# A change to a kernel

A Trainium2 kernel in raw Bass. Each change is traced through the code before it is run; then its result is given, and at the end why.

## The inputs

From the reference program:

~~~python
D_MODEL = 1024
BATCH = 1
SEQ = 1024
DEPTH = 2
RET_HEADS = 4
RET_DK = 128
RET_DV = 256
RET_CHUNK = 128
RET_QK_W = RET_HEADS * RET_DK
RET_V_W = RET_HEADS * RET_DV
DN_HEADS = 8
DN_DK = 128
DN_DV = 128
DN_CHUNK = 64
DN_QK_W = DN_HEADS * DN_DK
DN_V_W = DN_HEADS * DN_DV
CONV_K = 4
CONV_W = 2 * DN_QK_W + DN_V_W
ROPE_BASE = 10000.0
EPS = 1e-6
SPLITS = (RET_QK_W, RET_QK_W, RET_V_W, RET_V_W,
          DN_QK_W, DN_QK_W, DN_V_W, DN_V_W, DN_HEADS, DN_HEADS,
          D_MODEL, D_MODEL)
IN_W = sum(SPLITS)
kernel_name = "hybrid_retention_gated_deltanet_parallel"
_drawn_inputs = setup_inputs
def setup_inputs(seed: int = 0) -> dict:
    key = jax.random.key(seed)
    ks = jax.random.split(key, 12)
    f32 = jnp.float32
    x = jax.random.normal(ks[0], (BATCH, SEQ, D_MODEL), f32)
    norm_gain = 1.0 + 0.02 * jax.random.normal(ks[1], (DEPTH, D_MODEL), f32)
    w_in = jax.random.normal(ks[2], (DEPTH, D_MODEL, IN_W), f32) * D_MODEL ** -0.5
    conv_w = jax.random.normal(ks[3], (DEPTH, CONV_K, CONV_W), f32) * CONV_K ** -0.5
    a_log = jnp.log(jax.random.uniform(ks[4], (DEPTH, DN_HEADS), f32, 1.0, 16.0))
    dt = jnp.exp(jax.random.uniform(ks[5], (DEPTH, DN_HEADS), f32, np.log(1e-3), np.log(1e-1)))
    dt_bias = dt + jnp.log(-jnp.expm1(-dt))
    dn_norm_gain = 1.0 + 0.02 * jax.random.normal(ks[6], (DEPTH, DN_DV), f32)
    w_up_ret = jax.random.normal(ks[7], (DEPTH, RET_V_W, D_MODEL), f32) * RET_V_W ** -0.5
    w_up_dn = jax.random.normal(ks[8], (DEPTH, DN_V_W, D_MODEL), f32) * DN_V_W ** -0.5
    w_out = jax.random.normal(ks[9], (DEPTH, D_MODEL, D_MODEL), f32) * D_MODEL ** -0.5
    final_gain = 1.0 + 0.02 * jax.random.normal(ks[10], (D_MODEL,), f32)
    return {"x": x, "norm_gain": norm_gain, "w_in": w_in, "conv_w": conv_w, "a_log": a_log,
            "dt_bias": dt_bias, "dn_norm_gain": dn_norm_gain, "w_up_ret": w_up_ret,
            "w_up_dn": w_up_dn, "w_out": w_out, "final_gain": final_gain}
def setup_inputs(seed=0):
    import zlib
    import numpy as np
    out = dict(_drawn_inputs(seed))
    spreads = {}
    factors = {'dn_norm_gain': 6.295, 'final_gain': 2.92}
    for name, (base, spread) in spreads.items():
        noise = np.random.default_rng([zlib.crc32(name.encode()), seed]).standard_normal(out[name].shape)
        drawn = base * np.exp(spread * noise) if base else spread * noise
        out[name] = __import__('jax').numpy.asarray(drawn.astype(out[name].dtype))
    for name, factor in factors.items():
        out[name] = (out[name] * factor).astype(out[name].dtype)
    return out
~~~

## The kernel

This version passes the check below. Parts that the changes do not touch are left out, as marked.

~~~python
from contextlib import ExitStack
import numpy as np
import concourse.bass as bass
from concourse import mybir
F32 = mybir.dt.float32
F32R = mybir.dt.float32r
ALU = mybir.AluOpType
ACT = mybir.ActivationFunctionType
P = 128
D_MODEL, SEQ, DEPTH = 1024, 1024, 2
KT = D_MODEL // P
HALF = 512
NHALF = SEQ // HALF
CPH = HALF // P
NCH = SEQ // P
RH, RDV = 4, 256
DH = 8
DK = 128
# ... lines 19 to 24 left out
BASE = 16
NB = P // BASE
LEVELS = [16, 32, 64]
NLV = len(LEVELS)
LVW = P // 2
# ... lines 30 to 36 left out
C_ID, C_UP, C_NT, C_NL, C_BD, C_ONE, C_LV = 0, P, 2 * P, 3 * P, 4 * P, 5 * P, 6 * P
C_E = C_LV + (NLV - 1) * LVW
C_ALL = C_E + BASE
# ... lines 40 to 46 left out
        self.sem, self.per = handle, per
    def after(self, t, k):
        return t * self.per + (self.per + k)
def constants():
# ... lines 51 to 54 left out
    for s in LEVELS[:-1]:
        level = (row // (2 * s) == col // (2 * s)) & (row % (2 * s) < s) & (col % (2 * s) >= s)
        parts.append(level.reshape(P, P // (2 * s), 2, s)[:, :, 1, :].reshape(P, LVW))
    parts.append(row % BASE == col[:, 0:BASE])
    masks = np.concatenate([np.asarray(p, np.float32) for p in parts], 1)
    half = DK // 2
    inv = np.power(np.float32(10000.0), -np.arange(half, dtype=np.float32) / np.float32(half)).astype(np.float32)
# ... lines 62 to 68 left out
        ret[h, :, P:2 * P] = np.exp((col + 1.0) * lg)
        ret[h, :, 2 * P] = np.exp((P - 1 - i) * lg) * DK ** -0.5
        ret[h, :, 2 * P + 1] = np.exp(P * lg)
    return {"masks": masks, "rope": rope.reshape(P, 2 * SEQ), "ret": ret.astype(np.float32)}
# ... lines 73 to 80 stand in the diff
        for c in range(CPH):
            at(3 * c, "ks", c)
            at(3 * c + 1, "xu", c)
# ... lines 84 to 118 stand in the diff
    out, pieces = [], 0
    def spread(n):
        nonlocal waiting
        silus = []
        while waiting and n > 0:
            x = waiting.pop(0)
# ... lines 125 to 135 stand in the diff
            if pieces % (2 * KT) == 0:
                waiting.insert(0, ("split", pieces // (2 * KT)))
            out.append(("fill", 1))
            pieces += 1
            if pieces % KT == 0:
                i = pieces // KT - 1
                what, b = blocks[i // 2], i % 2
                out.append(("evac", i // 2, what, b))
                if what in "KQV":
# ... lines 145 to 154 stand in the diff
def build(nc, x, norm_gain, w_in, conv_w, a_log, dt_bias, dn_gain, w_up_ret, w_up_dn, w_out, final_gain,
          masks, rope, ret, out):
    ctx = ExitStack()
    with ctx:
        def sb(name, shape, dt=F32):
            return ctx.enter_context(nc.sbuf_tensor(name, shape, dt))
        def signal(name, per):
            s = Signal(ctx.enter_context(nc.semaphore(name)), per)
            signals.append(s)
# ... lines 164 to 172 left out
        mk = sb("mk", [P, C_ALL])
# ... lines 174 to 182 left out
        def lower(ap, i):
            return ap.rearrange("p (g w s) -> p g w s", w=2, s=LEVELS[i])[:, :, 1, :]
        def bcast4(ap):
            return ap.unsqueeze(1).to_broadcast([P, CPH, P])
        place = {"at": 0}
        def plan(at=0):
            place["at"] = at
        o_all = nc.alloc_sbuf_tensor_at("o_all", [P, KT, SEQ], F32, offset=arena_at + 4 * O_ALL_AT)
        def ar(name, shape, dt=F32):
            n = int(np.prod(shape[1:]))
            a = place["at"]
            place["at"] = a + n
            assert place["at"] <= ARENA, (name, place)
            if dt is F32:
                v = arena[:, a:a + n]
                if len(shape) == 3:
                    v = v.rearrange("p (a b) -> p a b", a=shape[1])
                if len(shape) == 4:
                    v = v.rearrange("p (a b c) -> p a b c", a=shape[1], b=shape[2])
                return v
            return nc.alloc_sbuf_tensor_at(name, shape, dt, offset=arena_at + 4 * a)
# ... lines 204 to 207 left out
        kqv = ar("kqv", [P, 3, SEQ])
        gate_t = ar("gate_t", [P, 2, HALF])
        sq = ar("sq", [P, HALF])
        sz = ar("sz", [P, SEQ])
        osq = sq
# ... lines 213 to 219 stand in the diff
        vv = ar("vv", [P, CPH, LVW])
        xs, xm = vv[:, 0, :].rearrange("p (c i) -> p c i", c=CPH), vv[:, 1, :].rearrange("p (c i) -> p c i", c=CPH)
        uu = ar("uu", [P, P])
        vn = ar("vn", [P, 2, P])
        state = ar("state", [P, 2, P])
        ky = ar("ky", [P, 6, CPH])
        nse, egl, qe = (ar(n, [P, 2, CPH]) for n in ("nse", "egl", "qe"))
# ... lines 227 to 277 left out
        dense_ps = ctx.enter_context(nc.psum_tensor("dense_ps", [P, 2, HALF], F32))
        wk = [ctx.enter_context(nc.psum_tensor(f"work{n}", [P, HALF], F32)) for n in range(6)]
# ... lines 280 to 283 left out
        l_dram = nc.dram_tensor("l_scratch", [NB, CPH, BASE, BASE], F32)
# ... lines 285 to 317 left out
        kqv_ok = signal("kqv_ready", 6)
# ... lines 319 to 322 left out
        hs_ok = signal("head_scalars", 1)
        m_ok, dec_ok = signal("masked_gc", 2), signal("decay_ready", 2)
        egc_ok, egl_ok, qd_ok = signal("exp_gc_ready", 1), signal("exp_gc_last", 1), signal("q_dec_ready", 1)
        gram_ps, kt_ps, qt_ps = signal("gram_psum", 1), signal("k_tokens_psum", 1), signal("q_tokens_psum", 1)
        kq_ps, vt_ps = signal("kq_psum", 1), signal("v_tokens_psum", 1)
        ky_s, ky_p, vs_ok = signal("key_scalars", 6), signal("key_power", 1), signal("v_scale", 1)
        nl_ok, sv_s = signal("neg_l_ready", 1), signal("solve_steps", 2 * BASE - 1)
        l_st, l_in = signal("l_blocks_stored", 16 * NB), signal("l_blocks_loaded", 16)
        x_ps, x_ok = signal("x_psum", NLV), signal("x_ready", NLV)
        v_ps, vv_ok = signal("level_v_psum", NLV), signal("level_v_ready", NLV)
# ... lines 333 to 370 left out
        def _(eng):
# ... lines 372 to 387 left out
            with eng.Fori(0, DEPTH) as lay:
# ... lines 389 to 413 left out
                def row_load(h, b):
                    u = eng.snap(l * (2 * DH) + (2 * h + b))
                    eng.wait_ge(m_ok.sem, m_ok.after(u, 0))
                    settled(eng)
                    eng.wait_ge(egc_ok.sem, egc_ok.after(u, 0))
# ... lines 419 to 431 stand in the diff
                    settled(eng)
                    eng.dma_start(lb, l_dram[:, :, :, :].rearrange("a c i k -> a (c i k)").unsqueeze(1)
# ... lines 434 to 453 stand in the diff
                        load_w(m + BLK_HEADS + 7, w_src(l, w_in, DZ0 + P + h * P))
# ... lines 455 to 465 stand in the diff
                    for j in range(2):
                        load_w(m + 2 + j, w_src(l, w_in, RV0 + j * P + h * RDV))
                    for j in range(2):
                        load_w(m + 4 + j, w_src(l, w_in, RZ0 + j * P + h * RDV))
# ... lines 470 to 501 left out
        def _(eng):
            def turn(bank, blocks):
                for c, src in enumerate(blocks):
                    mm = eng.transpose(wk[bank][:, c * P:(c + 1) * P], src, ident)
                return mm
            def dense_pieces(g, slot, hi, lo, inc=1, ready=None, halves=range(NHALF)):
                for b in halves:
                    seg = slice(b * HALF, (b + 1) * HALF)
                    for k in range(KT):
# ... lines 511 to 521 left out
                        mm = eng.matmul(dense_ps[:, b, :], w_lo[:, slot, k, :], hi[:, k, seg],
# ... lines 523 to 530 left out
            for i in range(NCH):
                eng.wait_ge(xin_in[i % 2], 16 * (i // 2 + 1))
                for a in range(2):
                    if i >= 1:
                        eng.wait_ge(xin_ok, 2 * i - 1 + a)
                    mm = turn(a, [xin[:, i % 2, (4 * a + c) * P:(4 * a + c + 1) * P] for c in range(4)])
                    if a == 1:
                        mm.then_inc(xin_ps, 1)
                    else:
                        mm.then_inc(out_ps, 1)
# ... lines 541 to 545 left out
            with eng.Fori(0, DEPTH) as lay:
# ... lines 547 to 555 left out
                for c in range(NCH):
                    mm = eng.transpose(wk[3][:, 16 * c:16 * c + 16], ba[:, c * P:(c + 1) * P], ident[0:16, 0:16])
                mm.then_inc(b_tokps.sem, 1)
# ... lines 559 to 564 left out
                for c in range(NCH):
                    mm = eng.transpose(wk[c // 4][0:DH, (c % 4) * P:(c % 4 + 1) * P], small[:, 1, :, c], ident)
                mm.then_inc(b_rowps.sem, 1)
                def delta_unit(kind, h):
                    b = 0 if kind in ("even", "even_last") else 1
                    nb = 1 - b
                    g0 = {"first": BLK_FIRST, "even": BLK_HEADS, "odd": BLK_HEADS + 3, "even_last": BLK_RET - 1,
                          "odd_last": BLK_RET + 2}[kind]
                    g = eng.snap(n + h * 6) if kind in ("even", "odd") else n
                    tn = eng.snap(l * (2 * DH) + (2 * h + b + 1))
# ... lines 575 to 580 stand in the diff
                    fills = stream()
                    def ch(j, c):
                        return kqv[:, j, nb * HALF + c * P:nb * HALF + (c + 1) * P]
                    for step in unit_schedule(kind):
                        what = step[0]
# ... lines 586 to 595 stand in the diff
                            turn(4, [ch(0, c) for c in range(CPH)]).then_inc(kt_ps.sem, 1)
                        elif what == "qt":
                            eng.wait_ge(kqv_ok.sem, kqv_ok.after(hn, 3 + nb))
                            if t is not None:
                                eng.wait_ge(ob_ok.sem, ob_ok.after(t, 0))
                            turn(1 + nb, [ch(1, c) for c in range(CPH)]).then_inc(qt_ps.sem, 1)
                        elif what == "kq":
                            eng.wait_ge(kqv_ok.sem, kqv_ok.after(hn, 3 + nb))
                            eng.wait_ge(sq_ok.sem, sq_ok.after(tn, 1))
                            for c in range(CPH):
                                mm = eng.matmul(wk[1 + nb][:, c * P:(c + 1) * P], ch(0, c), ch(1, c), start=True, stop=True)
                            mm.then_inc(kq_ps.sem, 1)
                        elif what == "vt":
                            eng.wait_ge(kqv_ok.sem, kqv_ok.after(hn, 5 + nb))
                            if t is not None:
                                eng.wait_ge(st_ok.sem, st_ok.after(t, CPH))
                            turn(0, [ch(2, c) for c in range(CPH)]).then_inc(vt_ps.sem, 1)
                        elif what == "turn":
                            i = step[1]
                            w = P if i < NLV - 1 else LVW
                            eng.wait_ge(xt_ok.sem, xt_ok.after(tn, i + 1))
                            if i == 0:
                                eng.wait_ge(nl_ok.sem, nl_ok.after(tn, 1))
                            if w < P:
                                settled(eng)
                            for c in range(CPH):
                                mm = eng.transpose(wk[3][0:w, c * w:(c + 1) * w], xT[nb][0:w, c, 0:w], ident[0:w, 0:w])
                            mm.then_inc(x_ps.sem, 1)
                        elif what == "level_v":
                            i = step[1]
                            if i == 0:
                                eng.wait_ge(kd_ok.sem, kd_ok.after(tn, 1))
# ... lines 628 to 637 stand in the diff
                            i = step[1]
                            w = P if i < NLV - 1 else LVW
                            eng.wait_ge(x_ok.sem, x_ok.after(tn, i + 1))
                            eng.wait_ge(vv_ok.sem, vv_ok.after(tn, i + 1))
                            if w < P:
                                settled(eng)
                            for c in range(CPH):
                                mm = eng.matmul(wk[5][0:w, c * LVW:(c + 1) * LVW], xx[0:w, c, 0:w], vv[0:w, c, :],
                                                start=True, stop=True)
                            mm.then_inc(xp_ps.sem, 1)
                        elif what == "ks":
                            c = step[1]
# ... lines 650 to 657 left out
                        elif what == "xu":
# ... lines 659 to 665 left out
                            eng.matmul(wk[0][:, P:2 * P], xT[b][:, c, :], u, start=True, stop=True).then_inc(xu_ps.sem, 1)
                        elif what == "so":
                            c = step[1]
                            first = b == 0 and c == 0
# ... lines 670 to 676 left out
                            dst = wk[1 + b][:, c * P:(c + 1) * P]
# ... lines 678 to 699 left out
                def ret_head(h, last):
# ... lines 701 to 706 left out
                    for hf in range(NHALF):
# ... lines 708 to 711 left out
                        def ch(ap, c):
                            return ap[:, hf * HALF + c * P:hf * HALF + (c + 1) * P]
# ... lines 714 to 720 left out
                        for c in range(CPH):
                            mm = eng.matmul(wk[1][:, c * P:(c + 1) * P], ch(rkq[:, 0, :], c), ch(rkq[:, 1, :], c),
# ... lines 723 to 727 left out
                        for e in range(2):
                            mm = turn(2 + e, [ch(rvT[:, e, :], c) for c in range(CPH)])
# ... lines 730 to 735 left out
                        for c in range(CPH):
# ... lines 737 to 741 left out
                            dst = wk[4 if c < 2 else 1][:, (c % 2) * RDV:(c % 2 + 1) * RDV]
                            eng.matmul(dst, rsc[:, c, :], rvt[:, c, :], start=True, stop=(cc == 0))
                            if cc:
                                eng.wait_ge(rst_ok.sem, rst_ok.after(t, cc))
                                mm = eng.matmul(dst, rqd[:, c, :], rstate[:, cc % 2, :], start=False, stop=True)
# ... lines 747 to 789 left out
        def _(eng):
# ... lines 791 to 803 left out
            with eng.Fori(0, DEPTH) as lay:
# ... lines 805 to 858 left out
                def delta_unit(kind, h):
                    b = 0 if kind in ("even", "even_last") else 1
                    nb = 1 - b
# ... lines 862 to 866 left out
                    hn = eng.snap(l * DH + (h + b))
                    hz = eng.snap(l * DH + h) if kind != "first" else None
                    hc = eng.snap(l * DH + (h + 1))
                    for step in unit_schedule(kind):
                        what = step[0]
                        if what == "evac":
                            blk, of, half = step[1:]
# ... lines 874 to 876 left out
                            elif of == "Z":
                                eng.wait_ge(dense_ok[half].sem, dense_ok[half].after(gg, 1))
                                eng.wait_ge(sz_ok.sem, sz_ok.after(hn, 0))
                                eng.wait_ge(gt_st[half].sem, gt_st[half].after(hc, 0))
                                eng.activation(gate_t[:, half, :], dense_ps[:, half, :], ACT.Tanh, scale=0.5)\
                                   .then_inc(zt_ok.sem, 1)
                            elif of in "DR":
                                a = "DR".index(of)
                                eng.wait_ge(dense_ok[half].sem, dense_ok[half].after(gg, 1))
                                eng.wait_ge(sz_ok.sem, sz_ok.after(hc, 0))
                                eng.wait_ge(gt_st[half].sem, gt_st[half].after(hc, 16 * a))
                                eng.activation(gate_t[:, half, :], dense_ps[:, half, :], ACT.Tanh, scale=0.5)\
                                   .then_inc(gt_ok.sem, 1)
                                eng.wait_ge(gt_ok.sem, gt_ok.after(hc, 2 * a + half + 1))
                                eng.sem_inc(dense_free[half].sem, 1)
                                eng.dma_start(gate_dram[a, bass.ds(h + 1, 1), :, half * HALF:(half + 1) * HALF]
                                              .rearrange("k p t -> p (k t)"), gate_t[:, half, :])\
                                   .then_inc(gt_st[half].sem, 16)
                            elif of in ("rk", "rq"):
                                ret_swap(l * RH, gg, ("rk", "rq").index(of), half)
                            else:
                                ret_v(l * RH, gg, int(of[2]), half)
                        elif what == "tanh":
                            i = step[1]
                            eng.wait_ge(conv_s.sem, conv_s.after(hc, 4 * (i + 1)))
                            eng.wait_ge(kqv_ok.sem, kqv_ok.after(hc, i - 1))
                            eng.activation(th[:, i % 2, :], acc[:, i % 2, :], ACT.Tanh, scale=0.5).then_inc(th_ok.sem, 1)
                        elif what == "dec":
                            w, wb = tn + step[1], (nb + step[1]) % 2
# ... lines 906 to 912 stand in the diff
                            for c in range(CPH):
                                ins = eng.activation(dect[:, c, :], dect[:, c, :], ACT.Exp,
                                                     bias=hs[:, 4, CPH * wb + c:CPH * wb + c + 1])
                            ins.then_inc(dec_ok.sem, 1)
                            eng.wait_ge(row_in.sem, row_in.after(w, 16))
                            eng.wait_ge(qd_ok.sem, qd_ok.after(w, 0))
                            eng.activation(egcb.rearrange("p c t -> p (c t)"), gcb, ACT.Exp).then_inc(egc_ok.sem, 1)
# ... lines 920 to 922 left out
                            eng.activation(egl[:, wb, :], egcb[:, :, P - 1], ACT.Copy).then_inc(egl_ok.sem, 1)
                        elif what == "kc":
                            eng.wait_ge(kqv_ok.sem, kqv_ok.after(hn, 1 + nb))
                            if t is not None:
                                eng.wait_ge(ks_ps[nb].sem, ks_ps[nb].after(hz, 0 if nb else CPH - 1))
                            eng.activation(kc[nb], kqv[:, 0, nb * HALF:(nb + 1) * HALF].rearrange("p (c t) -> p c t", c=CPH),
                                           ACT.Copy).then_inc(kc_ok.sem, 1)
                        elif what == "qt":
# ... lines 931 to 933 left out
                            eng.activation(sq, wk[1 + nb][:, :], ACT.Square).then_inc(sq_ok.sem, 1)
                        elif what == "turn":
# ... lines 936 to 939 left out
                            eng.activation(xx[0:w, :, 0:w], wk[3][0:w, 0:CPH * w].rearrange("p (c t) -> p c t", c=CPH),
                                           ACT.Copy).then_inc(x_ok.sem, 1)
# ... lines 942 to 951 left out
                        elif what == "store":
                            seg = slice(b * HALF, (b + 1) * HALF)
# ... lines 954 to 1054 left out
        def _(eng):
# ... lines 1056 to 1110 left out
            with eng.Fori(0, DEPTH) as lay:
# ... lines 1112 to 1151 left out
                def head_scalars(t, h):
                    eng.tensor_copy(hs, small[:, :, bass.ds(h, 1), :].rearrange("p a h c -> p a (h c)"))\
                       .then_inc(hs_ok.sem, 1)
                def ret_rope(t, j, b):
                    i = 2 * j + b
                    seg = slice(b * HALF, (b + 1) * HALF)
# ... lines 1158 to 1167 left out
                def delta_unit(kind, h):
                    b = 0 if kind in ("even", "even_last") else 1
                    nb = 1 - b
# ... lines 1171 to 1175 left out
                    hn = eng.snap(l * DH + (h + b))
                    hz = eng.snap(l * DH + h) if kind != "first" else None
                    hc = eng.snap(l * DH + (h + 1))
                    ns_of = slice(CPH * nb, CPH * nb + CPH)
                    def conv(i, k):
                        src = raw[:, (i // 2) % 2, k + i % 2 * HALF:k + (i % 2 + 1) * HALF]
                        wcol = cols[:, bass.ds(ROW_CONV + 24 * k + 8 * (1, 0, 2)[i // 2] + (h + 1), 1)]
                        if k == 0:
                            eng.wait_ge(raw_ok.sem, raw_ok.after(hc, i + 1))
                            eng.wait_ge(kqv_ok.sem, kqv_ok.after(hc, i - 1))
                            eng.tensor_scalar(acc[:, i % 2, :], src, wcol, None, ALU.mult).then_inc(conv_s.sem, 1)
                        else:
                            eng.wait_ge(conv_s.sem, conv_s.after(hc, 4 * i + k))
                            eng.scalar_tensor_tensor(out=acc[:, i % 2, :], in0=src, scalar=wcol, in1=acc[:, i % 2, :],
                                                     op0=ALU.mult, op1=ALU.add).then_inc(conv_s.sem, 1)
                    def silu(i):
                        old = l * (2 * DH) + (2 * h + i % 2)
                        eng.wait_ge(th_ok.sem, th_ok.after(hc, i + 1))
# ... lines 1194 to 1201 left out
                        eng.scalar_tensor_tensor(out=kqv[:, i // 2, i % 2 * HALF:(i % 2 + 1) * HALF], in0=th[:, i % 2, :],
                                                 scalar=1.0, in1=acc[:, i % 2, :], op0=ALU.add, op1=ALU.mult)\
                           .then_inc(kqv_ok.sem, 1)
                    for step in unit_schedule(kind):
# ... lines 1206 to 1209 left out
                        elif what == "conv":
                            conv(step[1], step[2])
                        elif what == "silu":
                            silu(step[1])
                        elif what == "z_silu":
                            half = step[1]
                            eng.wait_ge(zt_ok.sem, zt_ok.after(hn, half + 1))
                            eng.wait_ge(o_st[half].sem, o_st[half].after(hn, 0))
                            eng.scalar_tensor_tensor(out=sz[:, half * HALF:(half + 1) * HALF], in0=gate_t[:, half, :],
                                                     scalar=1.0, in1=dense_ps[:, half, :], op0=ALU.add, op1=ALU.mult)\
                               .then_inc(sz_ok.sem, 1)
                            eng.wait_ge(sz_ok.sem, sz_ok.after(hn, half + 1))
                            eng.sem_inc(dense_free[half].sem, 1)
                        elif what == "rope":
                            ret_rope(l * RH, step[1], step[2])
                        elif what == "head_scalars":
# ... lines 1226 to 1254 stand in the diff
                            eng.wait_ge(kt_ps.sem, kt_ps.after(tn, 1))
                            if t is not None:
                                eng.wait_ge(st_ps.sem, st_ps.after(t, 0))
                            eng.tensor_tensor(kd[nb], chunks(4), per_token(hs[:, 3, ns_of]), ALU.mult).then_inc(kd_ok.sem, 1)
                        elif what == "vs":
                            eng.wait_ge(ky_p.sem, ky_p.after(tn, 1))
                            eng.scalar_tensor_tensor(out=ky[:, 5, :], in0=ky[:, 4, :], scalar=0.5, in1=hs[:, 0, ns_of],
                                                     op0=ALU.mult, op1=ALU.mult).then_inc(vs_ok.sem, 1)
                        elif what == "qe":
# ... lines 1264 to 1267 left out
                            eng.tensor_scalar(qe[:, nb, :], qss, 4.0 * EPS * DK, 16.0 * EPS * EPS * DK, ALU.mult, ALU.add)\
                               .then_inc(qe_s.sem, 1)
                        elif what == "kq":
                            eng.wait_ge(kq_ps.sem, kq_ps.after(tn, 1))
                            eng.wait_ge(dec_ok.sem, dec_ok.after(tn, 2))
                            if t is not None:
                                eng.wait_ge(o_ps.sem, o_ps.after(t, 0))
                            eng.tensor_tensor(aT[nb], chunks(1 + nb), dect, ALU.mult).then_inc(aT_ok.sem, 1)
                        elif what == "vt":
                            eng.wait_ge(vt_ps.sem, vt_ps.after(tn, 1))
                            eng.wait_ge(vs_ok.sem, vs_ok.after(tn, 1))
                            eng.tensor_tensor(vb[nb], chunks(0), per_token(ky[:, 5, :]), ALU.mult).then_inc(vb_ok.sem, 1)
                        elif what == "level_v":
                            i = step[1]
                            eng.wait_ge(v_ps.sem, v_ps.after(tn, i + 1))
# ... lines 1283 to 1349 left out
                        elif what == "ob":
                            seg = slice(b * HALF, (b + 1) * HALF)
# ... lines 1352 to 1363 left out
                def ret_head(h, last):
# ... lines 1365 to 1374 left out
                    for hf in range(NHALF):
# ... lines 1376 to 1413 left out
                        for c in range(CPH):
                            o_src = wk[4 if c < 2 else 1][:, (c % 2) * RDV:(c % 2 + 1) * RDV]
                            ins = eng.tensor_scalar(ron[:, c, :], o_src, bmv[:, c, 0:1], brs[:, 1, c:c + 1],
# ... lines 1417 to 1457 left out
                for j in range(KT):
                    split_w(n + BLK_UPR + j + 1, (BLK_UPR + j + 1) % 2)
                    for b in range(NHALF):
                        seg = slice(b * HALF, (b + 1) * HALF)
# ... lines 1462 to 1483 left out
        def _(eng):
# ... lines 1485 to 1490 left out
            with eng.Fori(0, DEPTH) as lay:
# ... lines 1492 to 1494 left out
                for k in range(0, KT, 2):
                    eng.wait_ge(n_hi.sem, n_hi.after(l, k + 1))
                    eng.tensor_tensor(act_lo[:, k, :], hfull[:, k % HBUF, :], act_hi[:, k, :].bitcast(F32),
                                      ALU.subtract).then_inc(n_lo[0].sem, 1)
                split_w(n + BLK_K0, BLK_K0 % 2)
                split_w(n + BLK_FIRST, BLK_FIRST % 2)
                def delta_unit(kind, h):
                    b = 0 if kind in ("even", "even_last") else 1
                    nb = 1 - b
                    g0 = {"first": BLK_FIRST, "even": BLK_HEADS, "odd": BLK_HEADS + 3, "even_last": BLK_RET - 1,
                          "odd_last": BLK_RET + 2}[kind]
                    g = eng.snap(n + h * 6) if kind in ("even", "odd") else n
                    tn = eng.snap(l * (2 * DH) + (2 * h + b + 1))
                    t = eng.snap(l * (2 * DH) + (2 * h + b)) if kind != "first" else None
                    hn = eng.snap(l * DH + (h + b))
                    hz = eng.snap(l * DH + h) if kind != "first" else None
                    gcb3 = gcb.rearrange("p (c t) -> p c t", c=CPH)
                    for step in unit_schedule(kind):
                        what = step[0]
                        if what == "split":
                            idx = g0 + step[1] + 1
                            split_w(g + idx, idx % 2)
# ... lines 1517 to 1529 stand in the diff
                            eng.wait_ge(egc_ok.sem, egc_ok.after(tn, 1))
                            if t is not None:
                                eng.wait_ge(o_ps.sem, o_ps.after(t, 0))
                            eng.tensor_tensor(qd[nb], kqv[:, 1, nb * HALF:(nb + 1) * HALF]
# ... lines 1534 to 1537 left out
                delta_unit("first", -1)
                with eng.Fori(0, DH - 1) as h:
                    delta_unit("even", h)
# ... lines 1541 to 1543 left out
                def ret_head(h, last):
# ... lines 1545 to 1547 left out
                    for hf in range(NHALF):
                        if last and hf == 1:
                            for k in range(KT):
                                eng.wait_ge(od_hi.sem, od_hi.after(l, k + 1))
                                eng.tensor_tensor(act_lo[:, k, 0:HALF], stage[:, k % 4, :],
                                                  act_hi[:, k, 0:HALF].bitcast(F32), ALU.subtract).then_inc(od_lo_p.sem, 1)
# ... lines 1554 to 1564 left out
                for k in range(0, KT, 2):
                    eng.wait_ge(od_hi.sem, od_hi.after(l, KT + k + 1))
                    eng.tensor_tensor(act_lo[:, k, HALF:SEQ], stage[:, k % 4, :], act_hi[:, k, HALF:SEQ].bitcast(F32),
                                      ALU.subtract).then_inc(od_lo_p.sem, 1)
                for j in range(1, KT):
                    split_w(n + BLK_UPD + j + 1, (BLK_UPD + j + 1) % 2)
                for j in range(KT):
                    split_w(n + BLK_UPR + j + 1, (BLK_UPR + j + 1) % 2)
                    for b in range(NHALF):
                        seg = slice(b * HALF, (b + 1) * HALF)
# ... lines 1575 to 1581 left out
def kernel(**inputs):
# ... lines 1583 to 1588 left out
    for name, a in given.items():
        arrays[f"in_{name}"] = a
        args.append(nc.dram_tensor(f"in_{name}", a.shape, mybir.dt.from_np(a.dtype), kind="ExternalInput").ap())
# ... lines 1592 to 1595 left out
~~~

## The check

Each version is built for the chip and then run in the instruction-level simulator with its race detector on. The run must end, and the outputs must be finite and agree with the reference within bounds. A version can fail by a data race, a semaphore race, a deadlock, NaN or inf, wrong values, a read of memory that it has not written, or a refusal by the build. The simulator fills memory that was never written with NaN and refuses most reads of bytes that still belong to an earlier tile.

## Change 1, to the kernel above

~~~diff
--- before.py
+++ after.py
@@ -73,8 +73,8 @@
 UNIT_BLOCKS = {"first": "QVDR", "even": "KZQ", "odd": "VDR", "even_last": ("Z", "rk", "rq"), "odd_last": ("rv0", "rv1")}
 def unit_schedule(kind):
     blocks = UNIT_BLOCKS[kind]
-    shift = 8 if kind == "first" else 0
-    slots = [[] for _ in range(24 + shift)]
+    shift = 11 if kind == "first" else 0
+    slots = [[] for _ in range(32 if kind == "first" else 24)]
     def at(n, *step):
         slots[n].append(step)
     if kind != "first":
@@ -84,35 +84,38 @@
             at(3 * c + 2, "so", c)
         at(12, "osq")
         at(13, "og")
-        at(15, "on")
-        at(16, "ob")
-        at(18, "store")
+        at(14, "on")
+        at(15, "ob")
+        at(17, "store")
+    def begin(n, d):
+        at(n, "gram", d)
+        at(n + 1, "keys", d)
+        at(n + 2, "nl", d)
+    if kind == "first":
+        at(2, "mask", 0)
+        at(3, "dec", 0)
+        begin(6, 0)
     if kind != "odd_last":
-        at(shift, "gram")
-        at(shift + 1, "keys")
-        at(shift + 2, "nl")
+        at(shift + 1, "kc")
+        at(shift + 2, "kt")
+        at(shift + 2, "vs")
         for k in range(BASE - 1):
-            at(shift + 6 + k // 3, "solve", k)
-        at(shift + 11, "spread")
+            at(shift + 3 + k // 3, "solve", k)
+        at(shift + 4, "qt")
+        at(shift + 5, "qe")
+        at(shift + 7, "kq")
+        at(shift + 8, "spread")
         for n in range(NLV):
-            at(shift + 12 + 3 * n, "turn", n)
-            at(shift + 13 + 3 * n, "level_v", n)
-            at(shift + 14 + 3 * n, "level_x", n)
-        at(shift + 2, "kt")
-        at(shift + 3, "kc")
-        at(shift + 4, "vs")
-        at(shift + 9, "qt")
-        at(shift + 11, "qe")
-        at(shift + 12, "kq")
-        at(shift + 17, "vt")
-    if kind == "first":
-        at(4, "mask", 0)
-        at(5, "dec", 0)
+            at(shift + 9 + 3 * n, "turn", n)
+            at(shift + 10 + 3 * n, "level_v", n)
+            at(shift + 11 + 3 * n, "level_x", n)
+        at(shift + 20, "vt")
+    if kind == "even":
+        at(11, "head_scalars")
     if kind in ("first", "even", "odd"):
-        at(shift + 14, "mask", 1)
-        at(shift + 16, "dec", 1)
-    if kind == "even":
-        at(shift + 13, "head_scalars")
+        at(shift + 12, "mask", 1)
+        at(shift + 14, "dec", 1)
+        begin(shift + 18, 1)
     def taps(i):
         return [("conv", i, k) for k in range(TAPS)] + [("tanh", i)]
     waiting = {"first": taps(0) + taps(1), "odd": taps(3), "odd_last": [("rope", 1, 1)]}.get(kind, [])
@@ -125,11 +128,12 @@
             out.append(x)
             if x[0] == "tanh":
                 silus.append(("silu", x[1]))
-            else:
+            elif x[0] not in ("split", "z_silu"):
                 n -= 1
         waiting = silus + waiting
     for n, steps in enumerate(slots):
         out.extend(steps)
+        ahead = []
         for _ in range(2):
             if pieces == 2 * KT * len(blocks):
                 break
@@ -145,10 +149,12 @@
                     if not (kind == "even" and what == "Q" and b == 1):
                         waiting += taps(2 * "KQV".index(what) + b)
                 elif what == "Z":
-                    waiting.append(("z_silu", b))
+                    ahead.append(("z_silu", b))
                 elif what in ("rk", "rq") and not (kind == "even_last" and what == "rq" and b == 1):
                     waiting.append(("rope", ("rk", "rq").index(what), b))
-        spread(0 if shift + 6 <= n <= shift + 10 else 1 if shift <= n < shift + 13 else 2)
+        slot = n - shift
+        spread(0 if 3 <= slot < 8 else 1 if 0 <= slot < 18 and slot not in (12, 15) else 2)
+        waiting = ahead + waiting
     while waiting:
         spread(1)
     return out
@@ -213,7 +219,9 @@
         gcb = ar("gcb", [P, HALF])
         egcb = ar("egcb", [P, CPH, P])
         hs = ar("hs", [P, 5, NCH])
-        decl, dect, nl, xx, gd = (ar(n, [P, CPH, P]) for n in ("decl", "dect", "nl", "xx", "gd"))
+        dect, xx, gd = (ar(n, [P, CPH, P]) for n in ("dect", "xx", "gd"))
+        decl = [ar(f"decl{i}", [P, CPH, P]) for i in range(2)]
+        nl = decl
         on = gd
         kc, kd, vb, aT, qd, xT = ([ar(n, [P, CPH, P]) for _ in range(2)] for n in ("kc", "kd", "vb", "aT", "qd", "xT"))
         lb = ar("lb", [P, CPH, BASE * BASE])
@@ -419,13 +427,13 @@
                     settled(eng)
                     eng.dma_start(gcb, row_dram[bass.ds(h, 1), b * HALF:(b + 1) * HALF].to_broadcast([P, HALF]))\
                        .then_inc(row_in.sem, 16)
-                def l_blocks(u):
+                def l_blocks(u, half):
                     t = eng.snap(l * (2 * DH) + u)
                     eng.wait_ge(nl_ok.sem, nl_ok.after(t, 1))
                     settled(eng)
                     for a in range(NB):
                         seg = slice(BASE * a, BASE * (a + 1))
-                        eng.dma_start(l_dram[a].rearrange("c i k -> i c k"), nl[seg, :, seg]).then_inc(l_st.sem, 16)
+                        eng.dma_start(l_dram[a].rearrange("c i k -> i c k"), nl[half][seg, :, seg]).then_inc(l_st.sem, 16)
                     eng.wait_ge(l_st.sem, l_st.after(t, 16 * NB))
                     settled(eng)
                     eng.wait_ge(sv_s.sem, sv_s.after(t, 0))
@@ -434,20 +442,20 @@
                                   .to_broadcast([NB, BASE, CPH * BASE * BASE])).then_inc(l_in.sem, 16)
                 row_load(0, 0)
                 load_w(n + BLK_FIRST + 2, w_src(l, w_in, GD0))
+                row_load(0, 1)
+                l_blocks(0, 0)
                 load_w(n + BLK_FIRST + 3, w_src(l, w_in, GR0))
-                l_blocks(0)
-                row_load(0, 1)
                 load_w(n + BLK_HEADS, w_src(l, w_in, DK0 + P))
                 load_w(n + BLK_HEADS + 1, w_src(l, w_in, DZ0))
+                l_blocks(1, 1)
                 def unit_loads(h, more):
                     m = eng.snap(n + h * 6)
                     load_w(m + BLK_HEADS + 2, w_src(l, w_in, DQ0 + P + h * P))
-                    l_blocks(2 * h + 1)
                     row_load(h + 1, 0)
                     load_w(m + BLK_HEADS + 3, w_src(l, w_in, DV0 + P + h * P))
                     load_w(m + BLK_HEADS + 4, w_src(l, w_in, GD0 + P + h * P))
+                    l_blocks(2 * h + 2, 0)
                     load_w(m + BLK_HEADS + 5, w_src(l, w_in, GR0 + P + h * P))
-                    l_blocks(2 * h + 2)
                     row_load(h + 1, 1)
                     if more:
                         load_w(m + BLK_HEADS + 6, w_src(l, w_in, DK0 + 2 * P + h * P))
@@ -455,11 +463,11 @@
                     else:
                         load_w(m + BLK_HEADS + 6, w_src(l, w_in, DZ0 + P + h * P))
                         load_w(m + BLK_HEADS + 7, w_src(l, w_in, RK0))
+                    l_blocks(2 * h + 3, 1)
                 with eng.Fori(0, DH - 2) as h:
                     unit_loads(h, True)
                 unit_loads(DH - 2, False)
                 load_w(n + BLK_RET + 1, w_src(l, w_in, RQ0))
-                l_blocks(2 * DH - 1)
                 def ret_loads(h, more):
                     t = eng.snap(l * RH + h)
                     m = eng.snap(n + h * 6 + BLK_RET)
@@ -575,6 +583,7 @@
                     t = eng.snap(l * (2 * DH) + (2 * h + b)) if kind != "first" else None
                     hn = eng.snap(l * DH + (h + b))
                     hz = eng.snap(l * DH + h) if kind != "first" else None
+                    hc = eng.snap(l * DH + (h + 1))
                     def stream():
                         for j in range(len(UNIT_BLOCKS[kind])):
                             yield from dense_pieces(g + (g0 + j), (g0 + j) % 2, act_hi, act_lo)
@@ -586,10 +595,13 @@
                         if what == "fill":
                             next(fills)
                         elif what == "gram":
-                            eng.wait_ge(kqv_ok.sem, kqv_ok.after(hn, 1 + nb))
-                            eng.wait_ge(x_ok.sem, x_ok.after(tn, 0))
+                            d = step[1]
+                            half = (nb + d) % 2
+                            eng.wait_ge(kqv_ok.sem, kqv_ok.after(hc if d else hn, 1 + half))
+                            eng.wait_ge(x_ok.sem, x_ok.after(tn + d, 0))
                             for c in range(CPH):
-                                mm = eng.matmul(wk[3][:, c * P:(c + 1) * P], ch(0, c), ch(0, c), start=True, stop=True)
+                                k_c = kqv[:, 0, half * HALF + c * P:half * HALF + (c + 1) * P]
+                                mm = eng.matmul(wk[3][:, c * P:(c + 1) * P], k_c, k_c, start=True, stop=True)
                             mm.then_inc(gram_ps.sem, 1)
                         elif what == "kt":
                             eng.wait_ge(vv_ok.sem, vv_ok.after(tn, 0))
@@ -628,10 +640,10 @@
                             for c in range(CPH):
                                 dst = slice(c * LVW, (c + 1) * LVW)
                                 if i < NLV - 1:
-                                    mm = eng.matmul(wk[4][:, dst], nl[:, c, :], lower(xT[nb][:, c, :], i),
+                                    mm = eng.matmul(wk[4][:, dst], nl[nb][:, c, :], lower(xT[nb][:, c, :], i),
                                                     start=True, stop=True)
                                 else:
-                                    mm = eng.matmul(wk[4][0:LVW, dst], nl[LVW:P, c, 0:LVW], xT[nb][LVW:P, c, LVW:P],
+                                    mm = eng.matmul(wk[4][0:LVW, dst], nl[nb][LVW:P, c, 0:LVW], xT[nb][LVW:P, c, LVW:P],
                                                     start=True, stop=True)
                             mm.then_inc(v_ps.sem, 1)
                         elif what == "level_x":
@@ -906,7 +918,7 @@
                             eng.wait_ge(hs_ok.sem, hs_ok.after(hc, 1))
                             eng.wait_ge(m_ok.sem, m_ok.after(w, 1))
                             for c in range(CPH):
-                                ins = eng.activation(decl[:, c, :], decl[:, c, :], ACT.Exp,
+                                ins = eng.activation(decl[wb][:, c, :], decl[wb][:, c, :], ACT.Exp,
                                                      bias=hs[:, 1, CPH * wb + c:CPH * wb + c + 1])
                             ins.then_inc(dec_ok.sem, 1)
                             eng.wait_ge(m_ok.sem, m_ok.after(w, 2))
@@ -1226,29 +1238,33 @@
                             eng.wait_ge(dec_ok.sem, dec_ok.after(tn, 2))
                             head_scalars(hc, h + 1)
                         elif what == "gram":
-                            eng.wait_ge(gram_ps.sem, gram_ps.after(tn, 1))
+                            tw = eng.snap(tn + step[1])
+                            eng.wait_ge(gram_ps.sem, gram_ps.after(tw, 1))
                             eng.tensor_tensor(gd, chunks(3), bcast4(ident), ALU.mult).then_inc(ky_s.sem, 1)
-                            eng.wait_ge(ky_s.sem, ky_s.after(tn, 1))
+                            eng.wait_ge(ky_s.sem, ky_s.after(tw, 1))
                             eng.tensor_reduce(ky[:, 0, :], gd, mybir.AxisListType.X, ALU.add).then_inc(ky_s.sem, 1)
                         elif what == "keys":
-                            eng.wait_ge(ky_s.sem, ky_s.after(tn, 2))
+                            tw = eng.snap(tn + step[1])
+                            half = (nb + step[1]) % 2
+                            mine = slice(CPH * half, CPH * half + CPH)
+                            eng.wait_ge(ky_s.sem, ky_s.after(tw, 2))
                             eng.tensor_scalar(ky[:, 1, :], ky[:, 0, :], 0.25, EPS, ALU.mult, ALU.add).then_inc(ky_s.sem, 1)
-                            eng.wait_ge(ky_s.sem, ky_s.after(tn, 3))
+                            eng.wait_ge(ky_s.sem, ky_s.after(tw, 3))
                             eng.reciprocal(ky[:, 2, :], ky[:, 1, :]).then_inc(ky_s.sem, 1)
-                            eng.wait_ge(ky_s.sem, ky_s.after(tn, 4))
-                            eng.wait_ge(hs_ok.sem, hs_ok.after(hn, 1))
-                            eng.scalar_tensor_tensor(out=ky[:, 3, :], in0=ky[:, 2, :], scalar=-0.25, in1=hs[:, 0, ns_of],
+                            eng.wait_ge(ky_s.sem, ky_s.after(tw, 4))
+                            eng.wait_ge(hs_ok.sem, hs_ok.after(hc if step[1] else hn, 1))
+                            eng.scalar_tensor_tensor(out=ky[:, 3, :], in0=ky[:, 2, :], scalar=-0.25, in1=hs[:, 0, mine],
                                                      op0=ALU.mult, op1=ALU.mult).then_inc(ky_s.sem, 1)
-                            eng.scalar_tensor_tensor(out=nse[:, nb, :], in0=ky[:, 2, :], scalar=-0.25, in1=hs[:, 2, ns_of],
+                            eng.scalar_tensor_tensor(out=nse[:, half, :], in0=ky[:, 2, :], scalar=-0.25, in1=hs[:, 2, mine],
                                                      op0=ALU.mult, op1=ALU.mult).then_inc(ky_s.sem, 1)
                         elif what == "nl":
-                            eng.wait_ge(ky_s.sem, ky_s.after(tn, 6))
-                            eng.wait_ge(dec_ok.sem, dec_ok.after(tn, 1))
-                            eng.wait_ge(v_ps.sem, v_ps.after(tn, 0))
-                            eng.wait_ge(l_st.sem, l_st.after(tn, 0))
+                            tw = eng.snap(tn + step[1])
+                            own = nl[(nb + step[1]) % 2]
+                            eng.wait_ge(ky_s.sem, ky_s.after(tw, 6))
+                            eng.wait_ge(dec_ok.sem, dec_ok.after(tw, 1))
                             for c in range(CPH):
-                                ins = eng.scalar_tensor_tensor(out=nl[:, c, :], in0=wk[3][:, c * P:(c + 1) * P],
-                                                               scalar=ky[:, 3, c:c + 1], in1=decl[:, c, :],
+                                ins = eng.scalar_tensor_tensor(out=own[:, c, :], in0=wk[3][:, c * P:(c + 1) * P],
+                                                               scalar=ky[:, 3, c:c + 1], in1=own[:, c, :],
                                                                op0=ALU.mult, op1=ALU.mult)
                             ins.then_inc(nl_ok.sem, 1)
                         elif what == "kt":
@@ -1517,13 +1533,14 @@
                         elif what == "mask":
                             w = tn + step[1]
                             eng.wait_ge(row_in.sem, row_in.after(w, 16))
-                            eng.wait_ge(nl_ok.sem, nl_ok.after(w, 0))
-                            eng.tensor_tensor(decl, bcast4(mk[:, C_NL:C_NL + P]), gcb3, ALU.subtract).then_inc(m_ok.sem, 1)
+                            eng.wait_ge(v_ps.sem, v_ps.after(w - 1 if step[1] else w, 0))
+                            eng.tensor_tensor(decl[(nb + step[1]) % 2], bcast4(mk[:, C_NL:C_NL + P]), gcb3, ALU.subtract).then_inc(m_ok.sem, 1)
                             eng.wait_ge(aT_ok.sem, aT_ok.after(w, 0))
                             eng.tensor_tensor(dect, gcb3, bcast4(mk[:, C_NT:C_NT + P]), ALU.add).then_inc(m_ok.sem, 1)
                         elif what == "keys":
-                            eng.wait_ge(ky_s.sem, ky_s.after(tn, 3))
-                            eng.wait_ge(vs_ok.sem, vs_ok.after(tn, 0))
+                            tw = eng.snap(tn + step[1])
+                            eng.wait_ge(ky_s.sem, ky_s.after(tw, 6))
+                            eng.wait_ge(vs_ok.sem, vs_ok.after(tw, 0))
                             eng.tensor_tensor(ky[:, 4, :], ky[:, 1, :], negh[:, 0:CPH], ALU.pow).then_inc(ky_p.sem, 1)
                         elif what == "qt":
                             eng.wait_ge(kqv_ok.sem, kqv_ok.after(hn, 3 + nb))
~~~

### Trace

1. The hunks in order.
 - `unit_schedule`: "first" has shift 11 and 32 slots, the others 24. `on`, `ob` and `store` move one slot earlier. `gram/keys/nl` become `begin(n, d)`, run at slot 6 for d=0 in "first" and at shift+18 for d=1 in first/even/odd. The solve, turn, mask and dec slots move.
 - `spread`: `split` and `z_silu` cost nothing. `z_silu` goes into `ahead`, which is put in front of `waiting` after the slot's spread. The zero-budget slots become 3..7.
 - SBUF: `decl` becomes two buffers and `nl` is the same pair.
 - DMA queue: `l_blocks(u, half)` is reordered against `row_load` and `load_w`.
 - PE: `hc` is added; `gram` takes K of `half` into `wk[3]`; `level_v` reads `nl[nb]`.
 - ACT: Exp runs on `decl[wb]`.
 - Vector: `gram`, `keys`, `nl` use `tw`, `half`, `mine`, `own`, and `nl` is written in place. The waits on `v_ps` and `l_st` are dropped.
 - Pool: `mask` waits on `v_ps`, and `keys` waits for `ky_s` 6.

2. Slot bounds and space. In "first" the largest index is nl at 11+20=31 and vt at 31, inside 32. In the others it is 20, inside 24. SBUF held `decl, dect, nl, xx, gd`, five arrays; it now holds three plus two of the same shape. There is no growth.

3. Is K ready for `gram` 0 in "first"? The initial list is taps(0)+taps(1), with budget 2 per slot before slot 11.
 - Slot 0: split, conv 0.0, conv 0.1.
 - Slot 1: conv 0.2, conv 0.3.
 - Slot 2: tanh 0, conv 1.0, conv 1.1, with silu 0 put in front.
 - Slot 3: silu 0.
 The gram at slot 6 waits `kqv_ok.after(hn, 1)`, which the earlier silu 0 meets.

4. Is K ready for `gram` 1 in "even"? Evac of K half 0 falls at the end of slot 3. With budget 1 from slot 8, the convs of half 0 fill slots 8 to 11. Slot 12 has tanh 0 and two convs after any free entry, and silu 0 comes out in slot 13. The gram is at 18 and waits `kqv_ok.after(hc, 1 + half)` with half=0. It is met. On `wk[3]`, `x_ok.after(tn + d, 0)` requires all NLV copies of unit tn, the last of which is turned at slot 15.

5. Can the mask overwrite a live `decl`/`nl`? For d=1, w=tn+1 uses the buffer last used by unit w-2=tn-1. Its readers are the `level_v` matmuls, and `v_ps.after(w - 1, 0)` is the completion of every unit up to tn-1. The DRAM stores of that buffer precede `l_in`, the solve and therefore those matmuls. `nl` waits `dec_ok.after(tw, 1)`, given after Exp has written the same buffer. The dropped waits are covered through the mask.

6. Do the early `keys` damage shared scalars? `ky` columns 0..3 are rewritten by Vector at slots 18 and 19. The Pool power reads column 1, but Vector's `vs` at slot 2 waited on `ky_p.after(tn, 1)`, so that read is over. `ky[:, 5, :]` is read by `vt` at 20 and rewritten only by the next `vs`. `ky[:, 4, :]` is guarded by `vs_ok.after(tw, 0)`. This closes. `gd` aliases `on`: the Vector gram waits `gram_ps`, whose matmuls follow the `ob` transposes on PE, and the Trainium skill's TensorE page has matmuls complete in program order.

7. Does the DMA reorder close a cycle? `row_load(0, 1)` waits on the mask and `egc_ok` of unit 0, both from the mask and dec at slots 2 and 3, ahead of `nl` at 8. `l_blocks(2h+2, 0)` waits on `nl` at slot 20 of "even", before "odd" needs `row_load(h+1, 1)`. The `load_w` body is left out, so its own waits cannot be counted. No cycle shows in the printed lines.

8. `z_silu` in "even": blocks K, Z, Q. Z takes pieces 16..31. Evac Z half 0 comes in slot 11, and `ahead` puts `z_silu` 0 in front. Slot 12 has a budget of 2 and emits it. Evac Z half 1 comes in slot 15, and slot 16 emits `z_silu` 1. The order is 0 then 1.

9. `z_silu` in "even_last": blocks ("Z", "rk", "rq"), and `waiting` starts empty.
 - Slot 0: split is inserted; budget 1 emits it.
 - Slots 0..3: pieces 1..8. In slot 3 pieces=8, so evac Z b=0 and `ahead=[z_silu 0]`. Then `spread(0)` and `waiting=[z_silu 0]`.
 - Slots 4..6: `spread(0)`. The loop `while waiting and n > 0` emits nothing, not even a free entry.
 - Slot 7: pieces=16, evac Z b=1, `ahead=[z_silu 1]`, `spread(0)`. Then `waiting = ahead + waiting` = [z_silu 1, z_silu 0].
 - Slot 8: split is inserted in front; `spread(1)` emits split, z_silu 1, z_silu 0.
 The order is reversed.

10. Does the reversed order matter on Vector? For half=1 the code waits `zt_ok.after(hn, 2)`; both tanh evacs have been issued in slots 3 and 7, so this is met. It writes `sz` half 1 and `.then_inc(sz_ok.sem, 1)`. Next comes `eng.wait_ge(sz_ok.sem, sz_ok.after(hn, half + 1))`, which for half=1 is base+2. The base counts the earlier heads, and this head has contributed one increment, so the semaphore stands at base+1. The only other printed `sz_ok` increment for this head is in `z_silu` 0, the next `z_silu` on the same Vector stream, behind this wait. The `per` of `sz_ok` is left out, but `after` adds k to the base whatever `per` is, so the gap of one remains.

11. Could another engine raise it? ACT's Z evac only waits on `sz_ok` at `after(hn, 0)`, and no printed line on PE, ACT or Pool increments it. Vector is stuck. PE then waits for `dense_free` to fill the rk block, and the other engines follow. The diff keeps "even_last" as a kind, and it is the last head's even unit in each layer. The old code appended `z_silu` and gave slot 3 a budget of 1, so half 0 went out before half 1.

12. Weighing. The riskiest new access, the in-place `nl` over `decl`, closes by `dec_ok` and the mask's `v_ps` wait, and no race was found in the printed lines. The reversed `z_silu` pair in slot 8 of "even_last" is fixed by the schedule and holds on every timing: Vector waits for a count that only its own later instruction can give. The forecast is a hang in layer 0, at the last head's even unit.

Verdict before the run: it deadlocks (chance of passing: 3 in 100).

### Result

The version deadlocked.

~~~text
DeadlockException: Deadlock detected!
simulate(): machine quiescent with 18 timeline(s) still parked — deadlock:
  Core 0: DVE waits for an instruction of its own.
  The program has branches, so an instruction said to be still to come may never run.
  Core 0: DVE is stuck at I-8380 (EventSemaphore, just before kernel.py:1230): z_silu_ready (Sem146) is 17 and must be >= 18. DVE I-7602 (TensorScalarPtr, kernel.py:1230) adds 1 on each pass of its loop, and DVE is stuck in that loop at I-8380; 3 more instructions would add to it.
  Core 0: PE is stuck at I-2497 (Matmult, kernel.py:526): dense_free0 (Sem121) is 50 and must be >= 51. DVE I-7604 (EventSemaphore, 
~~~

## Trying a fix

Steps 9 and 10 found this: `z_silu` 1 runs first in "even_last". For head 7, `after(hn, 2)` with `per` 2 gives z_silu_ready >= 18; one own increment leaves 17. PE's `dense_free0`, 50 against 51, follows. Restoring half order at the merge suffices.

~~~diff
--- before.py
+++ after.py
@@ -155,5 +155,6 @@
         slot = n - shift
         spread(0 if 3 <= slot < 8 else 1 if 0 <= slot < 18 and slot not in (12, 15) else 2)
-        waiting = ahead + waiting
+        gates = [x for x in waiting if x[0] == "z_silu"] + ahead
+        waiting = gates + [x for x in waiting if x[0] != "z_silu"]
     while waiting:
         spread(1)
~~~

In "even_last", slot 8 now emits split 1, then `z_silu` 0 and 1, so each count is reached by its own increment. PE's rk fill in slot 8 waits for `z_silu` 0, listed after it, but that needs only the earlier tanh. Other kinds keep their order, as no gate entry survives a zero-budget slot there. The remaining risk is a fault hidden after head 7, since the earlier units ran without a report. Chance of passing: 83 in 100.

The patched version passed the check.

The run confirms that half order closes this deadlock in the simulator; the patched version was not run on a chip. The patch cures the fault and gives up no part of the change: the `z_silu` entries still go in front of the rest, and in "even_last" both still come out in slot 8. "that needs only the earlier tanh" is false: `z_silu` also waits `o_st[half].after(hn, 0)`. The fill's wait stands in left-out lines, and the message bears it out: PE is stuck at a matmul that waits for `dense_free0`.

## Why change 1 failed

The rule comes from the code: an engine cannot pass a wait whose count needs an increment that only a later step of its own stream gives. Here each half waits for `half + 1`, so the halves must run in index order. A chip would hang too: the Trainium skill's PSUM page calls the VectorE queue strict FIFO, so the later step cannot pass the wait. The earlier kernel was protected by `append`, which keeps half order whatever the budgets are.

The trace in hindsight. The forecast was right. Step 9 decided it by running the list through slots 3, 7 and 8, and step 10 turned the reversed pair into a wait one short; both hold. Step 6 rested partly on left-out lines, since PE's `ob` transposes are not printed, and step 7 left the `load_w` waits uncounted. The patched version, which changes only the schedule's ordering, settles both for the simulator. The `per` that step 10 left open follows from the message. The trace named no second fault, and the run showed none.

To carry over. When a schedule generator moves entries to the front of a pending list and two of them can be pending at once, as across zero-budget slots, run the list by hand for every unit kind, and check that no step waits for a count that only a later step of its own engine can give.
